# A change to a kernel

A Trainium2 kernel in raw Bass. Each change is traced through the code before it is run; then its result is given, and at the end why.

## The inputs

From the reference program:

~~~python
D_MODEL = 1024
BATCH = 1
SEQ = 128
DEPTH = 1
DEC_BATCH = 1
DEC_SEQ = 512
PAST_LEN = 128
GRID_W = 64
EPS = 1e-6
POOL_WIDTH = 256
POOL_GROUPS = 4
POOL_WINDOWS = (2, 4, 8, 16)
HYENA_WIDTH = 256
HYENA_BANDS = 16
HYENA_EMB = 1 + 2 * HYENA_BANDS
HYENA_FFN = 64
SCONV_WIDTH = 256
NA_HEADS = 8
NA_HEAD_DIM = 64
NA_WIDTH = NA_HEADS * NA_HEAD_DIM
NA_ROWS = 8
NA_COLS = 16
QBLK_COLS = 16
KBLK_COLS = 32
CTX_QBLK = 128
N_BRANCH = 4
IN_WIDTH = POOL_WIDTH + 3 * HYENA_WIDTH + 3 * SCONV_WIDTH + 3 * NA_WIDTH
MOE_GROUPS = 4
MOE_EXPERTS_PER_GROUP = 8
MOE_TOP_K = 2
MOE_D_FF = 256
kernel_name = 'hybrid_dit_step'
~~~

The reference program's inputs, by name, type and shape:

~~~text
x_prompt: float32 [1, 128, 1024]
x_sample: float32 [1, 512, 1024]
cache_k: float32 [1, 1, 128, 8, 64]
cache_v: float32 [1, 1, 128, 8, 64]
c: float32 [1, 1024]
c_ctx: float32 [1024]
w_ada: float32 [1, 1024, 6144]
b_ada: float32 [1, 6144]
norm_mix: float32 [1, 1024]
w_in: float32 [1, 1024, 3328]
w_gate: float32 [1, 1024, 4096]
b_gate: float32 [1, 4096]
pool_w: float32 [1, 4, 64, 64]
pool_scale: float32 [1, 256]
hyena_conv: float32 [1, 3, 768]
hyena_f1: float32 [1, 33, 64]
hyena_fb1: float32 [1, 64]
hyena_f2: float32 [1, 64, 64]
hyena_fb2: float32 [1, 64]
hyena_f3: float32 [1, 64, 256]
hyena_freq: float32 [1, 64]
hyena_decay: float32 [1, 256]
hyena_bias: float32 [1, 256]
sconv_w: float32 [1, 3, 256]
na_rpb: float32 [1, 8, 15, 31]
w_br_a: float32 [1, 256, 1024]
w_br_b: float32 [1, 256, 1024]
w_br_c: float32 [1, 256, 1024]
w_br_d: float32 [1, 512, 1024]
w_out: float32 [1, 1024, 1024]
norm_ffn: float32 [1, 1024]
w_route_group: float32 [1, 1024, 4]
b_route_group: float32 [1, 4]
w_route_exp: float32 [1, 4, 1024, 8]
b_route_exp: float32 [1, 4, 8]
w_e_gate: float32 [1, 4, 8, 1024, 256]
w_e_up: float32 [1, 4, 8, 1024, 256]
w_e_down: float32 [1, 4, 8, 256, 1024]
norm_final: float32 [1024]
~~~

## The kernel

This version passes the check below. Parts that the changes do not touch are left out, as marked.

~~~python
from contextlib import ExitStack
import numpy as np
import concourse.bass as bass
from concourse import mybir
F32 = mybir.dt.float32
U32 = mybir.dt.uint32
I32 = mybir.dt.int32
ALU = mybir.AluOpType
ACT = mybir.ActivationFunctionType
AX = mybir.AxisListType
P = 128
D = 1024
KD = D // P
TC, TL = 128, 512
T = TC + TL
NT = T // P
GRID_W = 64
HEADS, HD = 8, 64
NG, NE, FF = 4, 8, 256
EXPERTS = NG * NE
EPS = 1e-6
SCALE = HD ** -0.5
NEG = -1e30
PAD = 8
CPAD = PAD
LPAD = PAD + TC + PAD
WPAD = LPAD + TL + PAD
NBL, NBC = 3 * TL // 4, 3 * TC // 4
RPB_R, RPB_C = 15, 31
BROWS = 14
RPB_PAD = 64
CAP = 112
BLOCKS = -(-T // CAP)
NPAIR = 2 * T
NOV = 16
W0 = 384
CW_ = 256
CHUNKS = [256, 512, 768, 1024, 1280, 1536, 0, 1792, 2048, 2304, 2560, 2816, 3072]
V_CHUNKS = (11, 12)
CHUNK_OF = {at // P + i: c for c, at in enumerate(CHUNKS) if c < 11 for i in range(2)}
SLOT = {t: n % 8 for n, t in enumerate([2, 3, 4, 5, 6, 7, 8, 9, 10, 11, 12, 13, 0, 1])}
BRANCHES = [(0, 0, 2), (2, 2, 2), (1, 1, 2), (3, 3, 4)]
def layout(items):
    at, out = 0, {}
    for name, n in items:
        out[name] = (at, at + n)
        at += n
    out["_"] = (0, at)
    return out
CB = layout([("ident", P), ("ones", P), ("before", P), ("window", GRID_W), ("negdist", NT), ("gid", NG),
             ("eid", NE), ("slot0", EXPERTS), ("pair", 2 * NT), ("invwin", 2), ("edge", 2 * 4 * PAD),
             ("eps", 1), ("thr", BLOCKS - 1), ("blk", 2 * (BLOCKS - 1)), ("iota", NOV), ("nopair", 1)])
CV = layout([("b_ada", 48), ("norm_mix", 8), ("b_gate", 32), ("norm_ffn", 8), ("pool_scale", 2),
             ("hyena_bias", 2), ("hyena_conv", 18), ("sconv_w", 6)])
CW = layout([("c", 16), ("fb1", 1), ("fb2", 1), ("freq", 1)])
def constants():
    f = np.float32
    blob = np.zeros((P, CB["_"][1]), f)
    def put(name, v):
        blob[:v.shape[0], CB[name][0]:CB[name][1]] = v
    i = np.arange(P)
    put("ident", np.eye(P))
    put("ones", np.ones((P, P)))
    put("before", i[:, None] < i[None, :])
    qc, kc = i[:, None] % GRID_W, np.arange(GRID_W)[None, :]
    ws = np.clip(qc - 8, 0, GRID_W - 16)
    put("window", np.where((kc >= ws) & (kc < ws + 16), 0.0, NEG))
    dist = np.concatenate([np.abs(np.arange(TC) - TC // 2) / (TC / 2), np.abs(np.arange(TL) - TL // 2) / (TL / 2)])
    put("negdist", -dist.reshape(NT, P).T)
    put("gid", np.tile(np.arange(NG) - 64.0, (P, 1)))
    put("eid", np.tile(np.arange(NE) - 64.0, (P, 1)))
    put("slot0", np.tile(np.arange(EXPERTS) * float(T), (P, 1)))
    put("pair", np.stack([s * T + t * P + i for s in range(2) for t in range(NT)], 1))
    win = np.array([[2, 8], [4, 16]])[i // 64]
    put("invwin", 1.0 / win)
    edge = np.ones((P, 2, 4, PAD))
    for s, L in enumerate((TC, TL)):
        for side in range(2):
            t = np.arange(PAD) + side * (L - PAD)
            w = win[:, :, None]
            cnt = np.clip(t - w // 2 + w, 0, L) - np.clip(t - w // 2, 0, L)
            edge[:, :, 2 * s + side] = w / cnt
    put("edge", edge.reshape(P, -1))
    put("eps", np.full((P, 1), EPS))
    put("thr", np.tile(CAP * (np.arange(BLOCKS - 1) + 1.0), (P, 1)))
    e, b = i[:32, None], np.arange(BLOCKS - 1)[None, :] + 1
    put("blk", np.stack([e + 0 * b, e * T + b * CAP], 2).reshape(32, -1))
    put("iota", np.tile(np.arange(NOV), (P, 1)))
    put("nopair", np.full((P, 1), 2.0 * NPAIR))
    def odd_dft(L):
        n = 3 * L // 2
        a = 2 * np.pi * ((2 * np.arange(n // 2)[None, :] + 1) * np.arange(n)[:, None] % (2 * n)) / (2 * n)
        fwd = np.concatenate([np.cos(a[:L]), -np.sin(a[:L])], 1)
        b = a[L // 2:L // 2 + L].T * 1.0
        inv = np.concatenate([np.cos(b), -np.sin(b)], 0) * (2.0 / n)
        return fwd.astype(f), inv.astype(f)
# ... lines 97 to 103 left out
    def embed(L):
        t = np.arange(L, dtype=f)
        w = f(2.0 * np.pi / L) * t
        bands = np.linspace(1e-4, 15, 16, dtype=f)
        a = (w[:, None] * bands).astype(f)
        return np.concatenate([(t / f(L - 1))[:, None], np.cos(a), -np.sin(a)], 1).T
# ... lines 110 to 151 left out
STEPS = make_steps()
AT = {s: n for n, s in enumerate(STEPS)}
# ... lines 154 to 169 left out
RING, HELD = 4, 2
SLOTF = 2048
LAST = {}
# ... lines 173 to 175 left out
LOADS = list(LAST.items())
# ... lines 177 to 183 left out
def job(m):
    n = m // 2
    return 2 * (n // NT) + m % 2, n % NT
def build(nc, I, O):
    with ExitStack() as ctx:
        def sb(name, n, parts=P, dt=F32):
            return ctx.enter_context(nc.sbuf_tensor(name, [parts, n], dt))
        def sem(name):
            return ctx.enter_context(nc.semaphore(name))
# ... lines 193 to 197 left out
        scT = sb("scT", 16)
        small = sb("small", 64)
        ssq, rms, rstd = small[:, 10:15], small[:, 15:20], small[:, 20:25]
        negmax, expsum, rowmax, rsum = small[:, 25:27], small[:, 27:29], small[:, 29:31], small[:, 31:33]
        nrm = small[:, 33:37]
        a1 = small[:, 38:54].rearrange("p (k m) -> p k m", k=2)
        RA = sb("hT_region", KD * T)
        RR = sb("ring_region", (RING + HELD) * SLOTF)
        RY = sb("mixer_region", 6 * T)
        RQ = sb("qkv_region", 12 * T)
        RP = sb("padded_region", 8 * WPAD)
        RD = sb("dft_region", 8 * NBL + 2 * NBC + 6 * TL + 2 * TC)
        RB = sb("bias_region", 2 * BROWS * GRID_W)
        RH = sb("hyena_region", 8800)
        def c_(name, parts=P):
            return cb[0:parts, CB[name][0]:CB[name][1]]
        def v_(name):
            return colv[:, CV[name][0]:CV[name][1]]
        ident = c_("ident")
        hT = RA[:, :].rearrange("p (k t) -> p k t", k=KD)
        ring = [RR[:, SLOTF * s:SLOTF * (s + 1)] for s in range(RING + HELD)]
# ... lines 219 to 237 left out
        def ada_row(c):
            return adr[0 if c < 4 else 1 if c < 10 else 2][c % 2]
        FLt = RD[:, 0:fl_n].rearrange("p (k f) -> p k f", k=4)
        FC = RD[:, fl_n:fl_n + 2 * NBC]
        il = fl_n + 2 * NBC
        IL = RD[:, il:il + 6 * TL].rearrange("p (k t) -> p k t", k=6)
        IC = RD[:, il + 6 * TL:il + 6 * TL + 2 * TC].rearrange("p (k t) -> p k t", k=2)
        merged = RD[:, 0:KD * T].rearrange("p (k t) -> p k t", k=KD)
        UF = RH[:, 0:2560].rearrange("p (t c) -> p t c", t=NT)
# ... lines 247 to 270 left out
        pwb = ctx.enter_context(nc.sbuf_tensor("pool_w_blocks", [P, 2, P], F32))
        wA = small[:, 0:5]
        wB = small[:, 5:10]
        wroute = RP[:, 0:KD * 36].rearrange("p (k n) -> p k n", k=KD)
        rbias = RP[:, 288:324]
        lg = RP[:, 324:504].rearrange("p (t n) -> p t n", t=NT)
        b0 = 504
        def take(n):
            nonlocal b0
            b0 += n
            return RP[:, b0 - n:b0]
# ... lines 282 to 295 left out
        idxrow = take(P)
        idx = RB[:, 0:EXPERTS + 1]
        idxo = RB[:, 64:66]
        fin_n = RH[:, 2 * D:3 * D]
        pair_ps = [ctx.enter_context(nc.psum_tensor(f"pair{i}", [P, 1024], F32)) for i in range(4)]
        rows_d = nc.dram_tensor("mod_rows", [64, P], F32, kind="Internal").ap()
        hid_d = nc.dram_tensor("h2_pairs", [NPAIR, D], F32, kind="Internal").ap()
        out_d = nc.dram_tensor("moe_pairs", [NPAIR, D], F32, kind="Internal").ap()
        rpb_d = nc.dram_tensor("rpb_by_column", [HEADS * RPB_R, GRID_W, GRID_W], F32, kind="Internal").ap()
        list_d = nc.dram_tensor("slot_lists", [EXPERTS * T, 1], F32, kind="Internal").ap()
        psum_full = [sem(f"psum_full{i}") for i in range(4)]
        psum_free = [sem(f"psum_free{i}") for i in range(4)]
        ring_full = [sem(f"ring_full{i}") for i in range(RING + HELD)]
        blob_in, vecs_in, x_in, filt_in, dft_in, cache_in, bias01_in, bias_in, pw_in, route_in, nfin_in = (
            sem(n) for n in ("blob_in", "vecs_in", "x_in", "filt_in", "dft_in", "cache_in", "bias01_in", "bias_in",
                             "pw_in", "route_in", "nfin_in"))
        rows_out, rows_in, list_init, list_out, idx_in = (
            sem(n) for n in ("rows_out", "rows_in", "list_init", "list_out", "idx_in"))
        rpb_out, cond_in, g2_out, g2_in = sem("rpb_out"), sem("cond_in"), sem("g2_out"), sem("g2_in")
        h2_out = [sem(f"h2_out{i}") for i in range(2)]
        x_again, kv_out, y_out = sem("x_again"), sem("kv_out"), sem("y_out")
        dve_own, act_own, pool_own = sem("dve_own"), sem("act_own"), sem("pool_own")
        (vec_done, scT_done, ssq_done, rms_done, xn_done, mod1_done, sin_in, sin_out, env_done, filt_done,
         abs_done, conv_done, u_done, hs_done, ysp_done, ya_pooled, yb_done, yc_done, padded_read, bias_ready01,
         bias_ready, exp_in, exp_out, merged_add, orow_done, mod_done, x1_done, ssq2_done, rms2_done,
         h2a_done, h2_done, gexp_in, gexp_out, mask_done, slots_done, flags_done, sel_done, list_ready) = (
            sem(n) for n in ("vec_done", "scT_done", "ssq_done", "rms_done", "xn_done", "mod1_done", "sin_in",
                             "sin_out", "env_done", "filt_done", "abs_done", "conv_done", "u_done", "hs_done",
                             "ysp_done", "ya_pooled", "yb_done", "yc_done", "padded_read", "bias_ready01",
                             "bias_ready", "exp_in", "exp_out", "merged_add", "orow_done", "mod_done",
                             "x1_done", "ssq2_done", "rms2_done", "h2a_done", "h2_done", "gexp_in", "gexp_out",
                             "mask_done", "slots_done", "flags_done", "sel_done", "list_ready"))
        def ps(step):
            return pair_ps[AT[step] % 4]
        def computed(eng, step):
            eng.wait_ge(psum_full[AT[step] % 4], AT[step] // 4 + 1)
        def drained(eng, step):
            eng.wait_ge(psum_free[AT[step] % 4], AT[step] // 4 + 1)
        def frees(ins, step):
            ins.then_inc(psum_free[AT[step] % 4], 1)
        def loaded(eng, name):
            slot, nth, _ = PLACE[name]
            eng.wait_ge(ring_full[slot], 16 * nth)
            return ring[slot]
        class Own:
            def __init__(self, eng, s):
                self.eng, self.s, self.n = eng, s, 0
            def put(self, ins):
                self.n += 1
                ins.then_inc(self.s, 1)
            def wait(self):
                self.eng.wait_ge(self.s, self.n)
            def link(self, ins):
                self.put(ins)
                self.wait()
        wsets = [(RA[:, 0:2048], RA[:, 2048:4096], RD[:, 0:2048]),
                 (RD[:, 2048:4096], RD[:, 4096:6144], RH[:, 6144:8192]),
                 (RR[:, 0:2048], RR[:, 2048:4096], RR[:, 4096:6144]),
                 (RR[:, 6144:8192], RR[:, 8192:10240], RR[:, 10240:12288])]
        wsets = [(a.rearrange("p (k f) -> p k f", k=KD), b.rearrange("p (k f) -> p k f", k=KD),
                  c.rearrange("p (k n) -> p k n", k=2)) for a, b, c in wsets]
        SETS = len(wsets)
        BUFS = 4
        xg = [RY[0:CAP, 0:D], RY[0:CAP, D:2 * D], RQ[0:CAP, D:2 * D], RH[0:CAP, 3 * D:4 * D]]
        sil = [RY[:, 2 * D + 256 * i:2 * D + 256 * (i + 1)].rearrange("p (f b) -> p f b", f=2) for i in range(2)]
        hid = [RY[:, 2 * D + 512 + 256 * i:2 * D + 512 + 256 * (i + 1)].rearrange("p (f b) -> p f b", f=2)
               for i in range(2)]
        xgT = [RP[:, D * i:D * (i + 1)].rearrange("p (k b) -> p k b", k=KD) for i in range(2)]
        yg = [RP[0:CAP, 2 * D:3 * D], RP[0:CAP, 3 * D:4 * D], RH[0:CAP, 4 * D:5 * D], RH[0:CAP, 5 * D:6 * D]]
        w_full = [sem(f"expert_weights{i}") for i in range(SETS)]
        xg_full = [sem(f"gathered{i}") for i in range(BUFS)]
        y_sent = [sem(f"scattered{i}") for i in range(BUFS)]
        xT_full, xT_free, gu_full, gu_free, dn_full, dn_free, sil_done = (
            sem(n) for n in ("moe_x_turned", "moe_x_drained", "moe_up_full", "moe_up_free", "moe_down_full",
                             "moe_down_free", "moe_silu_done"))
        scatters_done = sem("scatters_done")
        ov_idx_in, ov_idx_ready = sem("further_idx_in"), sem("further_idx_ready")
        ov_w = sem("further_weights")
        MX, MG, MD = pair_ps[0], pair_ps[1], pair_ps[2]
        fin_d = [RR[:, 2 * D * i:2 * D * (i + 1)].rearrange("p (s d) -> p s d", s=2) for i in range(2)]
        fin_in = [sem(f"pair_rows_in{i}") for i in range(2)]
        fin_sq, fin_rms, fin_done = sem("final_sq"), sem("final_rms"), sem("final_done")
        block = ctx.enter_context(nc.Block())
        def n_further(eng):
            eng.wait_ge(list_ready, 1)
            return eng.value_load(ovi[0:1, 2 * NOV:2 * NOV + 1].bitcast(I32), min_val=0, max_val=NOV)
        @block.sync
        def _(sp):
            w_in, w_gate, w_out, w_ada = I["w_in"][0], I["w_gate"][0], I["w_out"][0], I["w_ada"][0]
            sp.dma_start(cb[:, :], I["blob"]).then_inc(blob_in, 16)
            for name, _ in LOADS:
                at_slot, _, reader = PLACE[name]
                if reader:
                    computed(sp, reader)
                slot, landed = ring[at_slot], ring_full[at_slot]
                if name[0] in ("branch", "wout"):
                    src = w_out if name[0] == "wout" else [I["w_br_a"], I["w_br_c"], I["w_br_b"], I["w_br_d"]][name[1]][0]
                    at = 2 * P * name[-1]
                    sp.dma_start(slot.rearrange("p (k n) -> p k n", k=2),
                                 src[at:at + 2 * P, :].rearrange("(k p) n -> p k n", p=P)
                                 ).then_inc(landed, 16)
                else:
                    if name[0] == "ada":
                        src, at = w_ada, 512 * name[1] + CW_ * name[2]
                    elif name[0] == "win":
                        src, at = w_in, CHUNKS[name[1]]
                    else:
                        src, at = w_gate, D * BRANCHES[name[1]][1] + CW_ * name[2]
                    sp.dma_start(slot.rearrange("p (k n) -> p k n", k=KD),
                                 src[:, at:at + CW_].rearrange("(k p) n -> p k n", p=P)
                                 ).then_inc(landed, 16)
                if name == ("ada", 1, 1):
                    sp.dma_start(xrow[:, 0, :], I["x_prompt"][0]).then_inc(x_in, 16)
                    sp.dma_start(xrow[:, 1:NT, :], I["x_sample"][0].rearrange("(t p) d -> p t d", p=P)
                                 ).then_inc(x_in, 16)
                if name == ("branch", 3, 1):
                    computed(sp, ("O", 4 * NT - 1))
                    sp.wait_ge(kv_out, 32)
                    sp.dma_start(x1[:, 0, :], I["x_prompt"][0]).then_inc(x_again, 16)
                    sp.dma_start(x1[:, 1:NT, :], I["x_sample"][0].rearrange("(t p) d -> p t d", p=P)
                                 ).then_inc(x_again, 16)
            wg = I["w_e_gate"].rearrange("l g e (k p) f -> (l g e) p k f", p=P)
            wu = I["w_e_up"].rearrange("l g e (k p) f -> (l g e) p k f", p=P)
            wd = I["w_e_down"].rearrange("l g e (k p) n -> (l g e) p k n", p=P)
            def load_expert(e, s, done):
                for dst, src in zip(wsets[s], (wg, wu, wd)):
                    sp.dma_start(dst, src[e] if isinstance(e, int) else
                                 src[bass.ds(e, 1)].rearrange("a p k n -> (a p) k n")).then_inc(done, 16)
            computed(sp, ("route", NT - 1))
            load_expert(0, 0, w_full[0])
            sp.wait_ge(h2_done, NT)
            load_expert(1, 1, w_full[1])
            computed(sp, ("ada", 11))
# ... lines 429 to 436 left out
            with sp.If(n > 0):
                with sp.Fori(0, n) as i:
                    sp.wait_ge(dn_full, EXPERTS + i)
                    e = sp.value_load(ovi[0:1, bass.ds(i, 1)].bitcast(I32), min_val=0, max_val=EXPERTS - 1)
                    load_expert(e, 0, ov_w)
            sp.wait_ge(scatters_done, 1)
            for t in range(NT):
                if t >= 2:
# ... lines 445 to 455 left out
        def _(pool):
            own = Own(pool, pool_own)
            own.put(pool.memset(vrows[1], 0.0))
            own.put(pool.memset(pwb[:], 0.0))
            pool.wait_ge(pool_own, 2)
            for name, src in (("b_ada", I["b_ada"][0].rearrange("(r c) -> r c", c=P)),
# ... lines 462 to 485 left out
            def load_bias(h, done):
                for half in range(2):
                    at = h * RPB_R + 1 - half
                    src = rpb_d[at:at + BROWS].rearrange("r q c -> q r c")
                    pool.dma_start(bias[h][64 * half:64 * half + 64, :].rearrange("p (s c) -> p s c", s=BROWS),
                                   src).then_inc(done, 16)
            def mask_bias(h):
                w = c_("window").unsqueeze(1).to_broadcast([P, BROWS, GRID_W])
                b = bias[h].rearrange("p (s c) -> p s c", s=BROWS)
                return pool.tensor_tensor(b, b, w, ALU.add)
# ... lines 496 to 514 left out
            def mod_rows():
                computed(pool, ("O", 4 * NT - 1))
                drained(pool, ("rows",))
                pool.dma_start(rows_d[16:64, :], junk[0:48, 0:P]).then_inc(rows_out, 16)
                pool.wait_ge(rows_out, 16)
                rv = rows_d.rearrange("(i k) c -> i (k c)", k=KD)
                for i in range(2, 8):
                    pool.dma_start(rowb[:, i, :], rv[i].partition_broadcast(P)).then_inc(rows_in, 16)
            def router_weights():
                pool.dma_start(wroute[:, :, 0:NG], I["w_route_group"][0].rearrange("(k p) n -> p k n", p=P)
                               ).then_inc(route_in, 16)
                for g in range(NG):
                    pool.dma_start(wroute[:, :, NG + NE * g:NG + NE * (g + 1)],
                                   I["w_route_exp"][0, g].rearrange("(k p) n -> p k n", p=P)).then_inc(route_in, 16)
                pool.dma_start(rbias[:, 0:NG], I["b_route_group"][0].partition_broadcast(P)).then_inc(route_in, 16)
                pool.dma_start(rbias[:, NG:36], I["b_route_exp"][0].rearrange("g e -> (g e)").partition_broadcast(P)
                               ).then_inc(route_in, 16)
            for b in range(1, 4):
                if b == 3:
                    mod_rows()
                    router_weights()
                for dj in range(KD):
                    drained(pool, ("br", b, dj))
                    pool.tensor_tensor(merged[:, dj, :], merged[:, dj, :], gtmp, ALU.add).then_inc(merged_add, 1)
            for t in range(NT):
                k = 0 if t == 0 else 1
                pool.wait_ge(h2a_done, t + 1)
                if t == 0:
                    pool.wait_ge(rows_in, 96)
                pool.tensor_tensor(h2row[:, t % 2, :], h2row[:, t % 2, :], rowb[:, 6 + k, :], ALU.add
                                   ).then_inc(h2_done, 1)
                pool.wait_ge(h2_done, t + 1)
                for s in range(2):
                    pool.dma_start(hid_d[s * T + t * P:s * T + (t + 1) * P, :], h2row[:, t % 2, :]
                                   ).then_inc(h2_out[t % 2], 16)
            pool.dma_start(fin_n, I["norm_final"].partition_broadcast(P)).then_inc(nfin_in, 16)
            for t in range(NT):
                computed(pool, ("hT", t))
            for u in range(2, BUFS):
                own.put(pool.memset(xg[u], 0.0))
            pool.wait_ge(slots_done, 1)
            pool.wait_ge(list_init, 16)
            for n in range(2 * NT):
                pool.indirect_dma_start(list_d, bass.IndirectOffsetOnAxis(ap=slotu[:, n:n + 1].bitcast(U32), axis=0),
                                        c_("pair")[:, n:n + 1], None).then_inc(list_out, 16)
            pool.wait_ge(list_out, 32 * NT)
            pool.dma_start(idxrow[0:EXPERTS, 0:CAP],
                           list_d.rearrange("(e t) a -> e (t a)", e=EXPERTS)[:, 0:CAP]).then_inc(idx_in, 16)
            def gather(e, b, idx_ap):
                pool.indirect_dma_start(xg[b], None, hid_d, bass.IndirectOffsetOnAxis(ap=idx_ap, axis=0),
                                        bounds_check=NPAIR - 1, oob_is_err=False).then_inc(xg_full[b], 16)
            def scatter(b, idx_ap):
                pool.indirect_dma_start(out_d, bass.IndirectOffsetOnAxis(ap=idx_ap, axis=0), yg[b], None,
                                        bounds_check=NPAIR - 1, oob_is_err=False).then_inc(y_sent[b], 16)
            idxu = idx.bitcast(U32)
            drained(pool, ("turn",))
            pool.wait_ge(h2_out[0], 32 * 3)
            pool.wait_ge(h2_out[1], 32 * 2)
            pool.wait_ge(pool_own, own.n)
            for e in range(BUFS):
                gather(e, e, idxu[0:CAP, e:e + 1])
            def block_of(e, u):
                if e + BUFS <= EXPERTS:
                    pool.wait_ge(xT_full, e + 1)
                    gather(e + BUFS, u, idxu[0:CAP, e + BUFS:e + BUFS + 1])
                pool.wait_ge(dn_free, e + 1)
                scatter(u, idxu[0:CAP, e:e + 1])
            drained(pool, ("rows2",))
            pool.dma_start(rows_d[0:16, :], g2rows).then_inc(g2_out, 16)
            pool.wait_ge(g2_out, 16)
            for i in range(2):
                pool.dma_start(rowb[:, i, :],
                               rows_d[KD * i:KD * (i + 1), :].rearrange("k c -> (k c)").partition_broadcast(P)
                               ).then_inc(g2_in, 16)
            for e in range(EXPERTS):
                block_of(e, e % BUFS)
            still = small[:, 55:56]
            def step_over():
                pool.tensor_tensor(still, still, still, ALU.add)
            pool.memset(still, 0.0)
            n = n_further(pool)
            for u in range(BUFS):
                pool.wait_ge(y_sent[u], 16 * EXPERTS // BUFS)
            with pool.If(n > 0):
                with pool.Fori(0, n) as i:
                    at = pool.value_load(ovi[0:1, bass.ds(i + NOV, 1)].bitcast(I32), min_val=0,
                                         max_val=EXPERTS * T - CAP)
                    pool.dma_start(idxo[0:CAP, 0:1], list_d[bass.ds(at, CAP), :]).then_inc(ov_idx_in, 16)
                    pool.wait_ge(ov_idx_ready, i + 1)
                    step_over()
                    gather(0, 0, idxo[0:CAP, 1:2].bitcast(U32))
                    pool.wait_ge(dn_free, i + (EXPERTS + 1))
                    step_over()
                    scatter(0, idxo[0:CAP, 1:2].bitcast(U32))
                    pool.wait_ge(y_sent[0], i * 16 + (16 * EXPERTS // BUFS + 16))
            pool.sem_inc(scatters_done, 1)
        @block.scalar
        def _(act):
            own = Own(act, act_own)
            act.wait_ge(pool_own, 1)
            act.dma_start(vrows[1][0:8, :], I["c_ctx"].rearrange("(r c) -> r c", c=P)).then_inc(cond_in, 16)
            act.dma_start(vrows[1][8:16, :], I["c"][0].rearrange("(r c) -> r c", c=P)).then_inc(cond_in, 16)
            for n, name in enumerate(("hyena_fb1", "hyena_fb2", "hyena_freq")):
                act.dma_start(vrows[1][16 + n:17 + n, 0:64], I[name]).then_inc(cond_in, 16)
            def squares():
                act.wait_ge(x_in, 32)
                for t in range(NT):
                    own.put(act.activation(RA[:, D * t:D * (t + 1)], xrow[:, t, :], ACT.Square,
                                           accum_out=ssq[:, t:t + 1]))
                own.wait()
                act.activation(rms, ssq, ACT.Sqrt, bias=c_("eps"), scale=1.0 / D).then_inc(rms_done, 1)
            def vec(i):
                st = ("vec", i)
                computed(act, st)
                n = (CV if i == 0 else CW)["_"][1]
                frees(act.activation((colv if i == 0 else colw)[:, 0:n], ps(st)[:, 0:n], ACT.Copy), st)
                if i == 1:
                    drained(act, st)
                    act.activation(scT[:, :], colw[:, 0:16], ACT.Silu).then_inc(scT_done, 1)
            def p_tile(t):
                st = ("p", t)
                if t < 14:
                    s = SLOT[t]
                    if t == 10:
                        act.wait_ge(conv_done, 6)
                    computed(act, st)
                    own.put(act.activation(pt[:, s, CPAD:CPAD + TC], ps(st)[:, W0:W0 + TC], ACT.Copy))
                    frees(act.activation(pt[:, s, LPAD:LPAD + TL], ps(st)[:, W0 + TC:1024], ACT.Copy), st)
                else:
                    j = t - 14
                    dst = qT[:, j, :] if j < 4 else kT[:, j - 4, :]
                    computed(act, st)
                    frees(act.activation(dst, ps(st)[:, W0:1024], ACT.Copy), st)
            for st in STEPS:
                k = st[0]
                if k == "vec":
                    vec(st[1])
                elif k == "ada":
                    c = st[1]
                    computed(act, st)
                    if c in (4, 5):
# ... lines 656 to 663 left out
                elif k == "f3" and st[1] == 0:
                    act.wait_ge(filt_in, 80)
                    for t in range(NT):
                        act.activation(env[:, t, :], decay, ACT.Exp, scale=c_("negdist")[:, t:t + 1]
                                       ).then_inc(env_done, 1)
                elif k == "p":
# ... lines 670 to 729 left out
                elif k == "out":
                    t = st[1]
                    act.wait_ge(x1_done, t + 1)
                    own.link(act.activation(junk, x1[:, t, :], ACT.Square, accum_out=ssq[:, t:t + 1]))
                    act.activation(rms[:, t:t + 1], ssq[:, t:t + 1], ACT.Sqrt, bias=c_("eps"), scale=1.0 / D
                                   ).then_inc(ssq2_done, 1)
                elif k == "hT":
# ... lines 737 to 744 left out
            def turned(e, u, first=False):
                act.wait_ge(xT_full, e + 1)
                if not first:
                    act.wait_ge(gu_full, e - 1)
                act.activation(xgT[u % 2][:, :, 0:CAP], MX[:, :].rearrange("p (k b) -> p k b", k=KD)[:, :, 0:CAP],
                               ACT.Copy).then_inc(xT_free, 1)
            def silu(e, u, first=False):
                act.wait_ge(gu_full, e + 1)
                if not first:
                    act.wait_ge(gu_free, e - 1)
                act.activation(sil[u % 2][:, :, 0:CAP],
                               MG[:, 0:512].rearrange("p (f b) -> p f b", f=4)[:, 0:2, 0:CAP], ACT.Silu
                               ).then_inc(sil_done, 1)
            turned(0, 0, True)
# ... lines 759 to 771 left out
            for t in range(NT):
                act.wait_ge(fin_sq, t + 1)
                own.link(act.activation(junk, x1[:, t, :], ACT.Square, accum_out=ssq[:, t:t + 1]))
                act.activation(rms[:, t:t + 1], ssq[:, t:t + 1], ACT.Sqrt, bias=c_("eps"), scale=1.0 / D
                               ).then_inc(fin_rms, 1)
        @block.vector
        def _(dve):
            own = Own(dve, dve_own)
            link, put = own.link, own.put
            ts, tt, stt = dve.tensor_scalar, dve.tensor_tensor, dve.scalar_tensor_tensor
            put(dve.memset(RP[:, :], 0.0))
            def normalise():
                dve.wait_ge(rms_done, 1)
                link(dve.reciprocal(rstd, rms))
                for t in range(NT):
                    ts(xrow[:, t, :], xrow[:, t, :], rstd[:, t:t + 1], None, ALU.mult).then_inc(xn_done, 1)
            def conv3(dst, src, w):
                n = WPAD - 2 * PAD
                link(ts(dst[:, PAD:PAD + n], src[:, PAD - 1:PAD - 1 + n], w[0], None, ALU.mult))
                link(stt(dst[:, PAD:PAD + n], src[:, PAD:PAD + n], w[1], dst[:, PAD:PAD + n], ALU.mult, ALU.add))
                return stt(dst[:, PAD:PAD + n], src[:, PAD + 1:PAD + 1 + n], w[2], dst[:, PAD:PAD + n], ALU.mult,
                           ALU.add)
            def both(ap):
                return (ap[:, CPAD:CPAD + TC], ap[:, LPAD:LPAD + TL])
# ... lines 796 to 815 left out
                def taps(r):
                    return [w[:, 6 * k + r:6 * k + r + 1] for k in range(3)]
# ... lines 818 to 826 left out
            def short_conv(c):
                for t in (8 + c, 10 + c, 12 + c):
                    drained(dve, ("p", t))
                xc, bg, cg = (pt[:, SLOT[t + c], :] for t in (8, 10, 12))
                w = v_("sconv_w")
                link(tt(xc, xc, cg, ALU.mult))
                link(conv3(cg, xc, [w[:, 2 * k + c:2 * k + c + 1] for k in range(3)]))
                for s, d in enumerate((yT[:, 4 + c, 0:TC], yT[:, 4 + c, TC:T])):
                    tt(d, both(bg)[s], both(cg)[s], ALU.mult).then_inc(yc_done, 1)
            def pool_mixer(j):
                drained(dve, ("p", j))
                u = pt[:, SLOT[j], :]
                A, B = cvt[:, 0, :], cvt[:, 1, :]
# ... lines 840 to 846 left out
                else:
# ... lines 848 to 850 left out
                    link(dve.tensor_copy(A[half, 8:WPAD - 8], B[half, 8:WPAD - 8]))
                e = c_("edge").rearrange("p (j s c) -> p j s c", j=2, s=4)
                for s, at in enumerate((CPAD, CPAD + TC - PAD, LPAD, LPAD + TL - PAD)):
                    put(tt(A[:, at:at + PAD], A[:, at:at + PAD], e[:, j, s, :], ALU.mult))
                own.wait()
                for s, d in enumerate((pooled[:, j, 0:TC], pooled[:, j, TC:T])):
                    stt(d, both(A)[s], c_("invwin")[:, j:j + 1], both(u)[s], ALU.mult, ALU.subtract
                        ).then_inc(ya_pooled, 1)
            def spectrum(kt):
# ... lines 860 to 877 left out
            def hyena_out(c):
                st = ("idft", c)
                computed(dve, st)
                outs = (yT[:, 2 + c, 0:TC], yT[:, 2 + c, TC:T])
                put(ts(outs[0], ps(st)[:, W0:W0 + TC], nrm[:, 2 * c:2 * c + 1], None, ALU.mult))
                frees(ts(outs[1], ps(st)[:, W0 + TC:1024], nrm[:, 2 * c + 1:2 * c + 2], None, ALU.mult), st)
                drained(dve, st)
                for s in range(2):
                    put(stt(outs[s], both(uc[:, c, :])[s], v_("hyena_bias")[:, c:c + 1], outs[s], ALU.mult, ALU.add))
                own.wait()
                put(tt(outs[0], outs[0], both(x0[:, c, :])[0], ALU.mult))
                tt(outs[1], outs[1], both(x0[:, c, :])[1], ALU.mult).then_inc(yb_done, 1)
# ... lines 890 to 913 left out
            def attention_out(n):
                st = ("O", n)
                computed(dve, st)
                dve.wait_ge(exp_out, 2 * n + 2)
                if n:
                    drained(dve, ("O", n - 1))
                link(dve.reciprocal(rsum, expsum))
                if n >= 1:
                    computed(dve, ("OT", n - 1))
                put(ts(orow[:, 0:HD], ps(st)[:, 0:HD], rsum[:, 0:1], None, ALU.mult))
                frees(ts(orow[:, HD:P], ps(st)[:, HD:P], rsum[:, 1:2], None, ALU.mult), st)
# ... lines 925 to 937 left out
            def ada_columns(c):
                st = ("adaT", c)
                computed(dve, st)
                b = v_("b_ada")[:, 4 * c:4 * c + 4].unsqueeze(2).to_broadcast([P, 4, 2])
                if c == 0:
                    drained(dve, ("vec", 0))
                frees(tt(ada[:, 8 * c:8 * c + 8].rearrange("p (m k) -> p m k", k=2),
                         ps(st)[:, 0:8].rearrange("p (m k) -> p m k", k=2), b, ALU.add), st)
            def col(part, k):
                return ada[:, 16 * part:16 * part + 16].rearrange("p (m k) -> p k m", k=2)[:, k, :]
            for st in STEPS:
# ... lines 949 to 990 left out
                elif k == "p" and st[1] in (0, 1):
                    pool_mixer(st[1])
                    if st[1] == 1:
                        dve.wait_ge(ya_pooled, 4)
                        dve.wait_ge(yc_done, 4)
                        dve.memset(small[:, 54:55], 0.0).then_inc(padded_read, 1)
                elif k == "S":
                    softmax(st[1])
# ... lines 999 to 1043 left out
                elif k == "pos":
# ... lines 1045 to 1047 left out
                    def first_max(vals, top, n, ids, scratch, out):
                        link(dve.tensor_reduce(top, vals, AX.X, ALU.max))
                        link(tt(out, vals, top.unsqueeze(2).to_broadcast([P, NT, n]), ALU.is_equal))
                        idb = ids.unsqueeze(1).to_broadcast([P, NT, n])
                        link(tt(scratch, out, idb, ALU.mult))
                        link(dve.tensor_reduce(r5[11], scratch, AX.X, ALU.min))
                        link(tt(out, r5[11].unsqueeze(2).to_broadcast([P, NT, n]), idb, ALU.is_equal))
                    first_max(gl, r5[0], NG, c_("gid"), gx[0], gx[2])
                    link(tt(gx[0], gl, r5[0].unsqueeze(2).to_broadcast([P, NT, NG]), ALU.subtract))
                    for t in range(NT):
                        put(tt(m32[:, t], el[:, t], gx[2][:, t, :].unsqueeze(2).to_broadcast([P, NG, NE]), ALU.mult))
                    own.wait()
                    link(tt(ex[0], m32[:, :, 0, :], m32[:, :, 1, :], ALU.add))
                    link(tt(ex[0], ex[0], m32[:, :, 2, :], ALU.add))
                    link(tt(ex[0], ex[0], m32[:, :, 3, :], ALU.add))
                    first_max(ex[0], r5[1], NE, c_("eid"), ex[4], ex[1])
                    link(stt(ex[3], ex[1], -3e38, ex[0], ALU.mult, ALU.add))
                    first_max(ex[3], r5[2], NE, c_("eid"), ex[4], ex[2])
                    tt(r5[3], r5[2], r5[1], ALU.subtract).then_inc(gexp_in, 1)
                    for t in range(NT):
                        g = gx[2][:, t, :].unsqueeze(2).to_broadcast([P, NG, NE])
                        put(tt(selA[:, t], ex[1][:, t, :].unsqueeze(1).to_broadcast([P, NG, NE]), g, ALU.mult))
                        put(tt(selB[:, t], ex[2][:, t, :].unsqueeze(1).to_broadcast([P, NG, NE]), g, ALU.mult))
                    own.wait()
                    flat = "p t g e -> p (t g e)"
                    tt(m32.rearrange(flat), selA.rearrange(flat), selB.rearrange(flat), ALU.add
                       ).then_inc(mask_done, 1)
                    dve.wait_ge(gexp_out, 1)
                    link(dve.tensor_reduce(r5[5], gx[1], AX.X, ALU.add))
                    link(ts(r5[6], r5[4], 1.0, None, ALU.add))
                    link(tt(r5[7], r5[5], r5[6], ALU.mult))
                    link(dve.reciprocal(wA, r5[7]))
                    put(tt(wB, wA, r5[4], ALU.mult))
                    computed(dve, st)
                    frees(tt(posb, ps(st)[:, 0:160].rearrange("p (t n) -> p t n", t=NT),
                             c_("slot0").unsqueeze(1).to_broadcast([P, NT, EXPERTS]), ALU.add), st)
                    drained(dve, st)
                    for s, sel in enumerate((selA, selB)):
                        sel3 = sel.rearrange("p t g e -> p t (g e)")
                        link(tt(sel3, sel3, posb, ALU.mult))
                        put(dve.tensor_reduce(slotf[:, NT * s:NT * (s + 1)], sel3, AX.X, ALU.add))
                    own.wait()
                    dve.tensor_copy(slotu.bitcast(U32), slotf).then_inc(slots_done, 1)
                elif k == "count":
                    computed(dve, st)
                    nb = BLOCKS - 1
                    frees(tt(fl5[0:32, 0:nb], ps(st)[0:32, 0:1].to_broadcast([32, nb]), c_("thr", 32), ALU.is_gt), st)
                    drained(dve, st)
                    dve.tensor_reduce(cnt[0:32, 0:1], fl5[0:32, 0:nb], AX.X, ALU.add).then_inc(flags_done, 1)
                elif k == "further":
                    computed(dve, st)
                    nb = BLOCKS - 1
                    link(dve.tensor_copy(cnt[0:32, 1:2], ps(st)[0:32, 0:1]))
                    frees(dve.tensor_copy(ovr[0:1, 2 * NOV:2 * NOV + 1], ps(st)[0:1, 8:9]), st)
                    for b in range(nb):
                        link(ts(ovs[0:32, NOV * b:NOV * (b + 1)], c_("iota", 32), float(b), cnt[0:32, 1:2],
                                ALU.subtract, ALU.is_equal))
                        ts(ovs[0:32, NOV * b:NOV * (b + 1)], ovs[0:32, NOV * b:NOV * (b + 1)], fl5[0:32, b:b + 1],
                           None, ALU.mult).then_inc(sel_done, 1)
                elif k == "lists":
                    computed(dve, st)
                    frees(dve.tensor_copy(ovr[0:1, 0:2 * NOV], ps(st)[0:1, 0:2 * NOV]), st)
                    drained(dve, st)
                    drained(dve, ("further",))
                    dve.tensor_copy(ovi[0:1, :].bitcast(I32), ovr[0:1, :]).then_inc(list_ready, 1)
                elif k == "turn":
                    computed(dve, st)
                    frees(dve.tensor_copy(idx.bitcast(U32)[0:CAP, 0:EXPERTS], ps(st)[0:CAP, 0:EXPERTS]), st)
            def hidden(e, u, first=False):
                dve.wait_ge(sil_done, e + 1)
                if not first:
                    dve.wait_ge(dn_full, e - 1)
                tt(hid[u % 2][:, :, 0:CAP], MG[:, 512:1024].rearrange("p (f b) -> p f b", f=4)[:, 0:2, 0:CAP],
                   sil[u % 2][:, :, 0:CAP], ALU.mult).then_inc(gu_free, 1)
            def result(e, u, i, first=False):
                dve.wait_ge(dn_full, e + 1)
                if not first:
                    dve.wait_ge(y_sent[u], i * 16)
                dve.tensor_copy(yg[u], MD[0:CAP, :]).then_inc(dn_free, 1)
            hidden(0, 0, True)
            for e in range(1, BUFS):
                hidden(e, e % 2, e < 2)
                result(e - 1, e - 1, 0, True)
            hidden(BUFS, 0)
            result(BUFS - 1, BUFS - 1, 0, True)
            with dve.Fori(1, EXPERTS // BUFS - 1) as i:
                for u in range(BUFS):
                    hidden(i * BUFS + (u + 1), (u + 1) % 2)
                    result(i * BUFS + u, u, i)
            last = EXPERTS // BUFS - 1
            for u in range(BUFS):
                if u < BUFS - 1:
                    hidden(last * BUFS + u + 1, (u + 1) % 2)
                result(last * BUFS + u, u, last)
            n = n_further(dve)
            with dve.If(n > 0):
                with dve.Fori(0, n) as i:
                    dve.wait_ge(ov_idx_in, i * 16 + 16)
                    dve.tensor_copy(idxo[0:CAP, 1:2].bitcast(U32), idxo[0:CAP, 0:1]).then_inc(ov_idx_ready, 1)
                    hidden(i + EXPERTS, 0)
                    dve.wait_ge(dn_full, i + (EXPERTS + 1))
                    dve.wait_ge(y_sent[0], i * 16 + 16 * EXPERTS // BUFS)
                    dve.tensor_copy(yg[0], MD[0:CAP, :]).then_inc(dn_free, 1)
            dve.wait_ge(nfin_in, 16)
            dve.wait_ge(g2_in, 32)
            for t in range(NT):
                kind = 0 if t == 0 else 1
                a, b = fin_d[t % 2][:, 0, :], fin_d[t % 2][:, 1, :]
                dve.wait_ge(fin_in[t % 2], 32 * (t // 2 + 1))
                link(ts(a, a, wA[:, t:t + 1], None, ALU.mult))
                link(stt(a, b, wB[:, t:t + 1], a, ALU.mult, ALU.add))
                link(tt(a, a, rowb[:, kind, :], ALU.mult))
                tt(x1[:, t, :], x1[:, t, :], a, ALU.add).then_inc(fin_sq, 1)
                dve.wait_ge(fin_sq, t + 1)
                dve.wait_ge(fin_rms, t + 1)
                link(dve.reciprocal(rstd[:, t:t + 1], rms[:, t:t + 1]))
                stt(x1[:, t, :], x1[:, t, :], rstd[:, t:t + 1], fin_n, ALU.mult, ALU.mult).then_inc(fin_done, 1)
        @block.tensor
        def _(pe):
            mm = pe.matmul
            def wide(ps_, lhsT, rhs, start, stop, m=P):
                mm(ps_[0:m, W0:W0 + TC], lhsT, rhs[:, 0:TC], start=start, stop=stop)
                return mm(ps_[0:m, W0 + TC:1024], lhsT, rhs[:, TC:T], start=start, stop=stop)
            def turn(out, in_, n=P):
                return pe.transpose(out, in_, ident[0:n, 0:n])
            def attention_s(m):
                h, t = job(m)
                a, j = HD * (h % 2), h // 2
                q = qT[a:a + HD, j, P * t:P * (t + 1)]
                keys = kT[a:a + HD, j, 0:TC] if t == 0 else ckT[a:a + HD, j, :]
                ins = mm(p_[:, W0:W0 + TC], q, keys, start=True, stop=True)
                if t:
                    ins = mm(p_[:, W0 + TC:1024], q, kT[a:a + HD, j, TC:T], start=True, stop=True)
                return ins
            for n, st in enumerate(STEPS):
# ... lines 1183 to 1203 left out
                elif k == "nrm":
                    pe.wait_ge(abs_done, 2)
                    for c in range(2):
                        for kind, tl in enumerate(((0,), (1, 2, 3, 4))):
                            for t in tl:
                                ins = mm(p_[:, 2 * c + kind:2 * c + kind + 1], env[:, t, P * c:P * (c + 1)],
                                         c_("ones")[:, 0:1], start=(t == tl[0]), stop=(t == tl[-1]))
                elif k == "ada":
                    if st[1] == 0:
# ... lines 1213 to 1364 left out
                elif k == "pos":
                    pe.wait_ge(mask_done, 1)
                    for t in range(NT):
                        for t2 in range(t + 1):
                            ins = mm(p_[:, EXPERTS * t:EXPERTS * (t + 1)], c_("before") if t2 == t else c_("ones"),
                                     m32[:, t2].rearrange("p g e -> p (g e)"), start=(t2 == 0), stop=(t2 == t))
                elif k == "count":
                    for t in range(NT):
                        ins = mm(p_[0:EXPERTS, 0:1], m32[:, t].rearrange("p g e -> p (g e)"), c_("ones")[:, 0:1],
                                 start=(t == 0), stop=(t == NT - 1))
                elif k == "further":
                    pe.wait_ge(flags_done, 1)
                    mm(p_[0:32, 0:1], c_("before")[0:32, 0:32], cnt[0:32, 0:1], start=True, stop=True)
                    ins = mm(p_[0:1, 8:9], cnt[0:32, 0:1], c_("ones")[0:32, 0:1], start=True, stop=True)
                elif k == "lists":
                    nb = BLOCKS - 1
                    pe.wait_ge(sel_done, nb)
                    ids = c_("blk", 32).rearrange("p (b i) -> p b i", i=2)
                    for i in range(2):
                        for b in range(nb):
                            ins = mm(p_[0:1, NOV * i:NOV * (i + 1)], ids[:, b, i:i + 1],
                                     ovs[0:32, NOV * b:NOV * (b + 1)], start=(b == 0), stop=(b == nb - 1))
                elif k == "turn":
                    pe.wait_ge(idx_in, 16)
                    ins = turn(p_[0:CAP, 0:EXPERTS], idxrow[0:EXPERTS, 0:CAP], EXPERTS)
                ins.then_inc(psum_full[n % 4], 1)
            for st in STEPS[-4:]:
                drained(pe, st)
            def turn_x(e, u, arrivals):
                pe.wait_ge(xg_full[u], arrivals)
                if not isinstance(e, int) or e:
                    pe.wait_ge(xT_free, e)
                for kt in range(KD):
                    ins = turn(MX[:, P * kt:P * kt + CAP], xg[u][:, P * kt:P * (kt + 1)], CAP)
                ins.then_inc(xT_full, 1)
            def up(e, u, s, arrived, weights, turned):
                pe.wait_ge(arrived, weights)
                pe.wait_ge(xT_free, turned)
                if not isinstance(e, int) or e:
                    pe.wait_ge(gu_free, e)
                for g, w in enumerate(wsets[s][0:2]):
                    for f in range(2):
                        for kt in range(KD):
                            ins = mm(MG[:, 512 * g + P * f:512 * g + P * f + CAP], w[:, kt, P * f:P * (f + 1)],
                                     xgT[u][:, kt, 0:CAP], start=(kt == 0), stop=(kt == KD - 1))
                ins.then_inc(gu_full, 1)
            def down(e, u, s):
                pe.wait_ge(gu_free, e + 1)
                if not isinstance(e, int) or e:
                    pe.wait_ge(dn_free, e)
                for half in range(2):
                    for f in range(2):
                        ins = mm(MD[0:CAP, 512 * half:512 * (half + 1)], hid[u][:, f, 0:CAP],
                                 wsets[s][2][:, f, 512 * half:512 * (half + 1)], start=(f == 0), stop=(f == 1))
                ins.then_inc(dn_full, 1)
            turn_x(0, 0, 16)
            for e in range(SETS):
                up(e, e % 2, e, w_full[e], 48, e + 1)
                turn_x(e + 1, (e + 1) % BUFS, 16 * ((e + 1) // BUFS + 1))
                if e:
                    down(e - 1, (e - 1) % 2, e - 1)
            with pe.Fori(1, EXPERTS // SETS) as i:
                for s in range(SETS):
                    e = i * SETS + s
                    up(e, s % 2, s, w_full[s], i * 48 + 48, e + 1)
                    turn_x(e + 1, (s + 1) % BUFS, i * 16 + 16 * ((s + 1) // BUFS + 1))
                    down(i * SETS + (s - 1), (s - 1) % 2, (s - 1) % SETS)
            down(EXPERTS - 1, (EXPERTS - 1) % 2, SETS - 1)
            n = n_further(pe)
            with pe.If(n > 0):
                with pe.Fori(0, n) as i:
                    turn_x(i + (EXPERTS + 1), 0, i * 16 + 16 * (EXPERTS // BUFS + 2))
                    up(i + EXPERTS, 0, 0, ov_w, i * 48 + 48, i + (EXPERTS + 2))
                    down(i + EXPERTS, 0, 0)
    return nc
_INS = ["x_prompt", "x_sample", "cache_k", "cache_v", "c", "c_ctx", "w_ada", "b_ada", "norm_mix", "w_in", "w_gate",
# ... lines 1441 to 1444 left out
_OUTS = [(1, TC, D), (1, TL, D), (1, 1, TC, HEADS, HD), (1, 1, TC, HEADS, HD)]
def kernel(**inputs):
# ... lines 1447 to 1456 left out
    for name, a in given.items():
        arrays[f"in_{name}"] = a
        aps[name] = nc.dram_tensor(f"in_{name}", a.shape, _mybir.dt.from_np(a.dtype), kind="ExternalInput").ap()
    outs = [nc.dram_tensor(f"out_{i}", shape, F32, kind="ExternalOutput").ap() for i, shape in enumerate(_OUTS)]
# ... lines 1461 to 1464 left out
~~~

## The check

Each version is built for the chip and then run in the instruction-level simulator with its race detector on. The run must end, and the outputs must be finite and agree with the reference within bounds. A version can fail by a data race, a semaphore race, a deadlock, NaN or inf, wrong values, a read of memory that it has not written, or a refusal by the build. The simulator fills memory that was never written with NaN and refuses most reads of bytes that still belong to an earlier tile.

## Change 1, to the kernel above

~~~diff
--- before.py
+++ after.py
@@ -29,7 +29,7 @@
 RPB_R, RPB_C = 15, 31
 BROWS = 14
 RPB_PAD = 64
-CAP = 112
+CAP = 80
 BLOCKS = -(-T // CAP)
 NPAIR = 2 * T
 NOV = 16
~~~

### Trace

1. The diff has one hunk: `CAP = 112` becomes `CAP = 80`. Directly it alters the partition height of `xg`, `yg`, the gathers and scatters, the `idxrow` width, the moving widths in `up`, the output height of `down`, and the bounds in `max_val=EXPERTS * T - CAP`. Through `BLOCKS = -(-T // CAP)` it takes BLOCKS from 6 to 8, so `nb` goes from 5 to 7, `thr` from 5 to 7 columns and `blk` from 10 to 14. No semaphore or bank is named differently.

2. Constants. `thr` becomes 80·(1..7) = 80..560. `blk` stacks two (32,7) arrays into (32,7,2), reshaped to 14, which equals the layout width `2 * (BLOCKS - 1)`. `put` slices by the same table, so shapes agree. The `cb` blob grows by 6 columns, 24 bytes a partition. The space total cannot be formed, since some allocations are left out.

3. Can the list overflow NOV = 16? An expert with k further blocks holds at least 80k + 1 pairs. There are 1280 pairs, so all further blocks together number at most 15. `2 * NOV` slots and `max_val=NOV` hold.

4. Does any list offset leave its bound? The largest is 31·640 + 7·80 = 20400, and `max_val` is 20480 − 80 = 20400. It is exactly equal. Since 8·80 = 640, the last block of an expert ends on its own list's end and does not run into the next expert's.

5. Counting chain. "count" compares the count with 7 thresholds into `fl5[0:32, 0:nb]`, then sums. "further" makes the exclusive prefix and the total. DVE loops b = 0..6 and increments `sel_done` seven times; PE has `pe.wait_ge(sel_done, nb)` with nb = 7. For b = 0 the slot is prefix + 0 with offset e·640 + 80, and for b = 6 the offset is e·640 + 560. "lists" accumulates 7 matmuls per i, with the i = 0 group closed before i = 1 starts. The second start clears bits and not data, as the Trainium skill's PSUM page states, so the first group's columns stay. The takes for `fl5` and `ovs` (7 and 112 columns needed) are in left-out lines; their widths are not guessed.

6. First blocks. `idxrow[0:32, 0:80]` is filled by DMA; `turn` writes `p_[0:80, 0:32]`, and DVE copies rows 0:80 to `idx`. Gathers write `xg[b]` of 80 rows, `turn_x` reads the same 80 with `ident[0:80,0:80]`, and `xgT[..., 0:80]` is written before `up` reads that width. `down` has M = 80, from partition 0, with 512 fp32 per half: one bank each. `yg` is written and scattered at 80 rows. Every reader uses the writer's height, so rows 80..111 are simply unused. Rows skipped as out of bounds in `xg[2]` and `xg[3]` are covered by the memset; for 0 and 1 earlier contents remain, and their index rows exceed NPAIR − 1, so the scatter drops them.

7. An expert with 81..112 pairs now takes the further path. Is it ordered? `xg_full[0]` reaches 9·16 = 144 after the dummy gather of column 32. Trip 0 on PE waits 16·10 = 160, trip 1 waits 176: one new gather each. Pool's gather follows `dn_free` ≥ 32, which follows `down(31)`, later on PE than `turn_x(32)`; matmuls complete in program order per the Trainium skill's TensorE page. So `xg[0]` is free.

8. Weights: SP waits `dn_full` ≥ 32 + i, after the last reader of set 0 (`down(28)` for i = 0, `down(31 + i)` later). PE waits `ov_w` ≥ 48i + 48, all three loads complete. At the last possible trip, i = 14, that is 720, equal to 15·48.

9. Indices and results: DVE waits `ov_idx_in` ≥ 16i + 16, writes `idxo` column 1, then Pool waits `ov_idx_ready` ≥ i + 1. Column 1 is rewritten only after Pool's `y_sent[0]` ≥ 16i + 144 of the previous trip. DVE overwrites `yg[0]` only after `y_sent[0]` ≥ 128 + 16i, and eight static scatters give 128. `hidden` rewrites `hid[0]` after DVE's own earlier wait `dn_full` ≥ 32 + i. No wait lacks its increment here. ACT's further loop is left out; its counts depend on the trip number and not on CAP in the printed helpers.

10. Weighing: every printed count and shape follows CAP or BLOCKS, and the list capacity holds at 15 of 16. The riskiest new access is the list read at 20400 + 80, closed by `max_val=EXPERTS * T - CAP` and a DRAM list of 20480 entries. What remains is the unseen width of `fl5` and `ovs` and the tight SBUF total, either of which would show as a refusal by the build. The forecast is a pass.

Verdict before the run: it passes the check (chance of passing: 80 in 100).

### Result

The version failed with a data race.

~~~text
RaceCondition: Single-core race (core 0)
READ(small) without proper synchronization with prior op WRITE(small) which is Pool instruction #191, but this READ is only synchronized with Pool instructions through #111.
Prior Instruction I-779 :  PL Memset out=[dt.float32@small_set+55:[[64, 128], [1, 1]]] mode=Const constant=0 
Current Instruction I-822 :  PL TensorTensor wait:S[further_idx_ready]>=R[Pool_tmp_819] out=[dt.float32@small_set+55:[[64, 128], [1, 1]]] in=[dt.float32@small_set+55:[[64, 128], [1, 1]], dt.float32@small_set+55:[[64, 128], [1, 1]]] op=AluOpType.add 
~~~

## Trying a fix

The message names two Pool instructions on `small` element 55: Memset I-779, Pool instruction #191, is the prior write; TensorTensor I-822 reads it with Pool order known only through #111. They are `pool.memset(still, 0.0)`, which increments nothing, and `step_over`, whose fused wait on `further_idx_ready` does not cover that memset. The add also both reads and writes `still` without an increment, so the second `step_over` and the next trip repeat the slip. `CAP = 80` sets it off: a count of 81 to 112 likely makes n positive, so the guarded loop runs. One repair is a completion count for the memset and for every add, waited on before each add. Keeping the wait before the add leaves the add itself directly in front of `gather` and `scatter`.

~~~diff
--- before.py
+++ after.py
@@ -590,7 +590,8 @@
                 block_of(e, e % BUFS)
             still = small[:, 55:56]
-            def step_over():
-                pool.tensor_tensor(still, still, still, ALU.add)
-            pool.memset(still, 0.0)
+            def step_over(count):
+                pool.wait_ge(pool_own, count)
+                pool.tensor_tensor(still, still, still, ALU.add).then_inc(pool_own, 1)
+            own.put(pool.memset(still, 0.0))
             n = n_further(pool)
             for u in range(BUFS):
@@ -602,8 +603,8 @@
                     pool.dma_start(idxo[0:CAP, 0:1], list_d[bass.ds(at, CAP), :]).then_inc(ov_idx_in, 16)
                     pool.wait_ge(ov_idx_ready, i + 1)
-                    step_over()
+                    step_over(i * 2 + own.n)
                     gather(0, 0, idxo[0:CAP, 1:2].bitcast(U32))
                     pool.wait_ge(dn_free, i + (EXPERTS + 1))
-                    step_over()
+                    step_over(i * 2 + (own.n + 1))
                     scatter(0, idxo[0:CAP, 1:2].bitcast(U32))
                     pool.wait_ge(y_sent[0], i * 16 + (16 * EXPERTS // BUFS + 16))
~~~

With N as `own.n` after the memset, the first add of trip i waits for N + 2i and the second for N + 2i + 1. Exactly that many increments precede each, and each new increment follows its wait, so none can be missing or early. No space is added. The risk is a second fault in the further loop, most of all in the left-out ACT part, or another loop hazard hidden by this one; the printed counts look sound. Chance of passing: 77 in 100.

The patched version passed the check.

The run confirms that the counted waits on `pool_own` satisfy the race detector and that no other fault shows with these inputs; the patched version was not run on a chip. The patch cures the reported fault and keeps `CAP = 80`. It gives up only the freedom of an add to start before the previous write of `still` is complete. The increments on the memset and on the adds were not tested apart, and neither result gives the number of trips. The forecast's risk in the left-out ACT part rested on unseen lines and did not show.

## Why change 1 failed

The deciding rule comes from the message: under this check, program order on Pool does not order a read after a write; a wait or an explicit drain must. Both lines stand in the passing kernel too. There `pool.If(n > 0)` likely was not entered, which kept the adds from running; the routing counts are not printed.

Only the checker is shown to object. Both operands start at partition 0, so each Q7 core reads partitions it wrote itself, whereas the Trainium skill's GPSIMD page warns of a different core's partitions. Besides, no printed line outside `step_over()` uses the value of `still`. No chip run was made.

The trace in hindsight. Step 7 recognised that experts with 81 to 112 pairs now enter the further path, and asked "Is it ordered?", but steps 7 to 9 tested only `xg[0]`, weights, indices and results. Step 9 quoted Pool's wait before the first `step_over()` call and its wait after the second, and skipped the calls themselves; no step visited `still`. Pool's part of the loop was treated as if it held only DMAs and waits.

Step 9's "No wait lacks its increment here" concerns waits that exist; the fault is a wait that does not. Step 10 therefore ranked a list bound as the riskiest new access. Its statement that only the unseen widths and the SBUF total remained was false, since the unordered pair on `still` stood in the printed code. Neither of those two stopped the patched version, which was built and passed. The arithmetic of steps 3, 4 and 8 recounts correctly: 15 further blocks, 20400, 720.

To carry over. When a smaller constant can make a runtime branch run, check every instruction in that branch, helper calls included, and each same-engine write and read on Pool for a wait or an explicit drain that orders them under this checker.
